# A change to a kernel

A Trainium2 kernel in Tile. Each change is traced through the code before it is run; then its result is given, and at the end why.

## The inputs

From the reference program:

~~~python
D_MODEL = 1024
BATCH = 1
SEQ = 1024
DEPTH = 2
CHUNK = 64
N_EVEN = (DEPTH + 1) // 2
N_ODD = DEPTH // 2
EPS = 1e-6
LRU_WIDTH = D_MODEL // 2
LRU_HEADS = 8
LRU_HEAD_DIM = LRU_WIDTH // LRU_HEADS
LRU_CONV = 4
LRU_C = 8.0
SCONV_WIDTH = D_MODEL // 2
SCONV_K = 3
EVEN_IN = 2 * LRU_WIDTH + 3 * SCONV_WIDTH
SPLIT_EVEN = (LRU_WIDTH, 2 * LRU_WIDTH, 2 * LRU_WIDTH + SCONV_WIDTH, 2 * LRU_WIDTH + 2 * SCONV_WIDTH)
EVEN_MIX = LRU_WIDTH + SCONV_WIDTH
POOL_WIDTH = D_MODEL // 2
POOL_WINDOWS = (2, 4, 8, 16)
POOL_GROUPS = len(POOL_WINDOWS)
POOL_GROUP = POOL_WIDTH // POOL_GROUPS
HGRN_WIDTH = D_MODEL // 2
HGRN_HEADS = 4
HGRN_DK = HGRN_WIDTH // HGRN_HEADS
HGRN_DV = HGRN_WIDTH // HGRN_HEADS
ODD_IN = POOL_WIDTH + 4 * HGRN_WIDTH
SPLIT_ODD = (POOL_WIDTH, POOL_WIDTH + HGRN_WIDTH, POOL_WIDTH + 2 * HGRN_WIDTH, POOL_WIDTH + 3 * HGRN_WIDTH)
ODD_MIX = POOL_WIDTH + HGRN_WIDTH
FFN_DIM = 256 * ((8 * D_MODEL // 3 + 255) // 256)
FFN_K = 3
~~~

The reference program's inputs, by name, type and shape:

~~~text
x: float32 [1, 1024, 1024]
g_mix: float32 [2, 1024]
g_ffn: float32 [2, 1024]
g_final: float32 [1024]
w_in_even: float32 [1, 1024, 2560]
w_out_even: float32 [1, 1024, 1024]
lru_conv_w: float32 [1, 4, 512]
lru_conv_b: float32 [1, 512]
lru_wa: float32 [1, 8, 64, 64]
lru_ba: float32 [1, 512]
lru_wi: float32 [1, 8, 64, 64]
lru_bi: float32 [1, 512]
lru_lambda: float32 [1, 512]
sconv_w: float32 [1, 3, 512]
w_in_odd: float32 [1, 1024, 2560]
w_out_odd: float32 [1, 1024, 1024]
pool_w: float32 [1, 4, 128, 128]
pool_scale: float32 [1, 512]
hgrn_lb_logits: float32 [1, 512]
hgrn_norm_g: float32 [1, 512]
ffn_w_up: float32 [2, 1024, 2816]
ffn_w_gate: float32 [2, 1024, 2816]
ffn_conv_w: float32 [2, 3, 2816]
ffn_conv_b: float32 [2, 2816]
ffn_w_down: float32 [2, 2816, 1024]
~~~

## The kernel

This version passes the check below.

~~~python
from contextlib import ExitStack, nullcontext
import numpy as np
import concourse.bass as bass
import concourse.tile as tile
from concourse import mybir
from concourse.masks import make_identity
from concourse._compat import with_exitstack
F32 = mybir.dt.float32
F32R = mybir.dt.float32r
U8 = mybir.dt.uint8
AF = mybir.ActivationFunctionType
ALU = mybir.AluOpType
P = 128
S = 1024
D = 1024
KT = D // P
FFN = 2816
NF = FFN // P
EPS = 1e-6
WIN = (2, 4, 8, 16)
LEVELS = (1, 2, 4, 8, 16, 32, 64)
CHUNKS = ((11, 11), (9, 9))
KODD = (3, 4, 5, 6, 2, 1, 0, 7)
NEVEN = tuple(t for i in range(4) for t in (i, 4 + i)) + tuple(t for i in range(4) for t in (8 + i, 16 + i, 12 + i))
ORDER = "H0 f2 g0 q1 O0 H1 q3 g1 q2 H2 f3 g2 O1 g3 H3 u2 O2 u3 P2 P3 u1 O3 P1 u0"
YAT = (3, 4, 7, 8)
_PCOLS = [
    ("g_mix", 16), ("g_ffn", 16), ("g_final", 8),
    ("lru_conv_w", 16), ("lru_conv_b", 4), ("lru_ba", 4), ("lru_bi", 4), ("lru_lambda", 4),
    ("sconv_w", 12), ("pool_scale", 4), ("hgrn_lb_logits", 4), ("hgrn_norm_g", 4),
    ("ffn_conv_w", 2 * 3 * NF), ("ffn_conv_b", 2 * NF),
]
PCOL = {}
_o = 0
for _n, _w in _PCOLS:
    PCOL[_n] = _o
    _o += _w
NPC = _o
@with_exitstack
def trunk_kernel(ctx, tc, xT, wie, wout, wio, wv, wug, wdn, wgate, wpool, params, masks, pinv, yT):
    nc = tc.nc
    cpool = ctx.enter_context(tc.tile_pool(name="cpool", bufs=1))
    rawp = ctx.enter_context(tc.tile_pool(name="rawp", bufs=3))
    whp = ctx.enter_context(tc.tile_pool(name="whp", bufs=5))
    qp = ctx.enter_context(tc.tile_pool(name="qp", bufs=41))
    pm = ctx.enter_context(tc.tile_pool(name="pm", bufs=3, space=bass.MemoryType.PSUM))
    pa = ctx.enter_context(tc.tile_pool(name="pa", bufs=2, space=bass.MemoryType.PSUM))
    dp = ctx.enter_context(tc.tile_pool(name="dp", bufs=1, space=bass.MemoryType.DRAM))
    V, A, G, T = nc.vector, nc.scalar, nc.gpsimd, nc.tensor
    prm = cpool.tile([P, NPC], F32, name="prm")
    nc.sync.dma_start(prm, params)
    def pc(name, i):
        c = PCOL[name] + i
        return prm[:, c:c + 1]
    def pcs(name, n):
        c = PCOL[name]
        return prm[:, c:c + n]
    ident = cpool.tile([P, P], F32, name="ident")
    make_identity(nc, ident)
    ones = cpool.tile([P, P], F32, name="ones")
    V.memset(ones, 1.0)
    ones_r = cpool.tile([P, P], F32R, name="ones_r")
    V.tensor_copy(ones_r, ones)
    warm = cpool.tile([P, 8], F32, name="warm")
    A.activation(warm, ones[:, :8], AF.Copy)
    wps = pa.tile([P, 4, P], F32, tag="aux", name="wps")
    for j in range(16):
        T.matmul(wps[:, j % 4, :], ones, ones, start=True, stop=True)
    V.tensor_copy(warm, wps[:, 0, :8])
    mhalf = cpool.tile([P, 8], F32, name="mhalf")
    V.memset(mhalf, -0.5)
    msk = cpool.tile([P, 15, P], U8, name="msk")
    xsp = dp.tile([D, S], F32, name="xsp")
    cnt = [0]
    def uid(s):
        cnt[0] += 1
        return f"{s}_{cnt[0]}"
    def wtile(s):
        return qp.tile([P, S], F32, tag="q", name=uid(s))
    class Halves:
        def __init__(self, s):
            self.t = [qp.tile([P, S], F32R, tag="q", name=uid(s)) for _ in range(2)]
        def __getitem__(self, key):
            p, a, c = key
            return self.t[a][p, c]
    def hltile(s):
        return Halves(s)
    def optile(s):
        return qp.tile([P, 2, 512], F32R, tag="q", name=uid(s))
    def split(dst, src, gcol=None):
        if gcol is None:
            A.activation(dst[:, 0, :], src, AF.Copy)
            V.tensor_tensor(dst[:, 1, :], src, dst[:, 0, :].bitcast(F32), ALU.subtract)
        else:
            A.activation(dst[:, 0, :], src, AF.Identity, scale=gcol)
            V.scalar_tensor_tensor(dst[:, 1, :], src, gcol, dst[:, 0, :].bitcast(F32), ALU.mult, ALU.subtract)
    def split2(dst, sl, src):
        A.activation(dst[:, 0, sl], src, AF.Copy)
        V.tensor_tensor(dst[:, 1, sl], src, dst[:, 0, sl].bitcast(F32), ALU.subtract)
    def rawtile():
        return rawp.tile([P, S], F32, tag="raw", name=uid("raw"))
    def wunit(src, cols):
        raw = rawtile()
        nc.sync.dma_start(raw[:, :cols], src)
        wt = whp.tile([P, 2, 512], F32R, tag="wh", name=uid("wh"))
        split(wt[:, :, :cols], raw[:, :cols])
        return wt
    def block(ws, rhs, parts, evac, prep=None, hooks=None, late=False):
        ps = {}
        nk = sum(parts)
        bounds = []
        k0 = 0
        for pt in parts:
            bounds.append((k0, k0 + pt))
            k0 += pt
        for bi, (k0, k1) in enumerate(bounds):
            if prep is not None:
                for k in range(k0, k1):
                    prep(k)
            for i, w in enumerate(ws):
                if k0 == 0:
                    ps[i] = pm.tile([P, 2, 512], F32, tag="ps", name=uid("ps"))
                if hooks and (bi, i) in hooks:
                    hooks[bi, i]()
                wt = wunit(w[:, k0 * P:k1 * P], (k1 - k0) * P)
                for n in range(2):
                    for k in range(k0, k1):
                        c = slice((k - k0) * P, (k - k0 + 1) * P)
                        for a, b in ((0, 0), (0, 1), (1, 0)):
                            T.matmul(ps[i][:, n, :], wt[:, a, c], rhs[k][:, b, n * 512:(n + 1) * 512],
                                     start=(k == 0 and a == 0 and b == 0), stop=(k == nk - 1 and a == 1))
                if k1 == nk and not late:
                    evac(i, ps[i].rearrange("p a b -> p (a b)"))
        if late:
            for i in range(len(ws)):
                evac(i, ps[i].rearrange("p a b -> p (a b)"))
    def stat_add(ss, i, x):
        if i == 0:
            A.activation(ss[:, :S], x[:, :S], AF.Square)
        else:
            sq = wtile("sq")
            A.activation(sq[:, :S], x[:, :S], AF.Square)
            V.tensor_tensor(ss[:, :S], ss[:, :S], sq[:, :S], ALU.add)
    def norm_cols(ss):
        ms = cpool.tile([P, 8], F32, tag="ms", bufs=2, name=uid("ms"))
        for hf in range(2):
            pt = pa.tile([P, 4, P], F32, tag="aux", name=uid("pst"))
            for j in range(4):
                c = (hf * 4 + j) * P
                T.matmul(pt[:, j, :], ss[:, c:c + P], ones, start=True, stop=True)
            V.tensor_scalar(ms[:, hf * 4:hf * 4 + 4], pt[:, :, 0], 1.0 / D, EPS, ALU.mult, ALU.add)
        rc = cpool.tile([P, 8], F32, tag="rc", bufs=2, name=uid("rc"))
        G.tensor_tensor(rc, ms, mhalf, ALU.pow)
        return rc
    def norm_bcast(rc):
        dg = wtile("dg")
        V.tensor_tensor(dg[:, :S].rearrange("p (a b) -> p a b", b=P), ident[:, None, :].broadcast_to((P, 8, P)),
                        rc[:, :, None].broadcast_to((P, 8, P)), ALU.mult)
        dh = hltile("dh")
        split(dh, dg[:, :S])
        rb = cpool.tile([P, S], F32, tag="rb", name=uid("rb"))
        for hf in range(2):
            sl = slice(hf * 512, hf * 512 + 512)
            pb = pa.tile([P, 512], F32, tag="aux", name=uid("psb"))
            for b in range(2):
                T.matmul(pb, ones_r, dh[:, b, sl], start=(b == 0), stop=(b == 1))
            A.activation(rb[:, sl], pb, AF.Copy)
        return rb
    def load_x(src, i):
        t = wtile("x")
        nc.sync.dma_start(t[:, :S], src[i * P:(i + 1) * P, :])
        return t
    def col4(s):
        return cpool.tile([P, 4], F32, name=s)
    def small_tables():
        lam = pcs("lru_lambda", 4)
        ab, nab, e, den, s1, s2, acc, cc, ncc = (col4(n) for n in
                                               ("ab", "nab", "e1", "den", "s1", "s2", "acc", "cc", "ncc"))
        ec = col4("ec")
        V.memset(ec, float(np.e))
        V.scalar_tensor_tensor(ab, lam, -1.0, lam, ALU.mult, ALU.max)
        V.tensor_scalar(nab, ab, -1.0, 0.0, ALU.mult, ALU.add)
        G.tensor_tensor(e, ec, nab, ALU.pow)
        V.tensor_scalar(den, e, 1.0, 2.0, ALU.mult, ALU.add)
        V.reciprocal(den, den)
        V.tensor_tensor(s1, e, den, ALU.mult)
        V.tensor_tensor(s2, s1, s1, ALU.mult)
        V.memset(acc, 1.0 / 17.0)
        for d in (15, 13, 11, 9, 7, 5, 3, 1):
            V.tensor_tensor(acc, acc, s2, ALU.mult)
            V.tensor_scalar(acc, acc, 1.0, 1.0 / d, ALU.mult, ALU.add)
        V.tensor_tensor(acc, acc, s1, ALU.mult)
        V.tensor_scalar(den, lam, -1.0, 0.0, ALU.mult, ALU.max)
        V.scalar_tensor_tensor(acc, acc, 2.0, den, ALU.mult, ALU.add)
        V.tensor_scalar(cc, acc, 8.0, 0.0, ALU.mult, ALU.add)
        V.tensor_scalar(ncc, acc, -8.0, 0.0, ALU.mult, ALU.add)
        lg = pcs("hgrn_lb_logits", 4)
        d0, pe, pr, lb, ol = (col4(n) for n in ("d0", "pe", "pr", "lb", "ol"))
        V.tensor_tensor(d0, lg, lg, ALU.subtract)
        A.activation(pe, d0, AF.Exp)
        V.reciprocal(pr, pe)
        V.tensor_tensor(pr, pr, pe, ALU.mult)
        V.tensor_tensor(lb, pr, pr, ALU.subtract)
        V.tensor_scalar(ol, lb, -1.0, 1.0, ALU.mult, ALU.add)
        return cc, ncc, lb, ol
    def op(ops, pr, j, src, gcol=None):
        ops[pr, j] = optile("op")
        split(ops[pr, j], src, gcol)
    def build_lo(ops, j, lo, g):
        ta = wtile("ta")
        b12, n1 = ta[:, 0:512], ta[:, 512:S]
        op(ops, 1, j, lo[:, 0:512], g)
        A.activation(b12, lo[:, 512:S], AF.Copy, scale=g)
        V.scalar_tensor_tensor(n1, lo[:, 0:512], g, b12, ALU.mult, ALU.subtract)
        op(ops, 5, j, n1, -1.0)
        return b12, n1
    def build_hi(ops, j, lo_, hi, g2):
        b12, n1 = lo_
        x21, x22 = hi[:, 0:512], hi[:, 512:S]
        tb = wtile("tb")
        t2, t3 = tb[:, 0:512], tb[:, 512:S]
        stt = V.scalar_tensor_tensor
        def s6():
            stt(t2, x22, g2, n1, ALU.mult, ALU.add)
            op(ops, 6, j, t2)
        def s3():
            op(ops, 3, j, x22, g2)
        def s7():
            stt(t3, x22, g2, b12, ALU.mult, ALU.subtract)
            op(ops, 7, j, t3)
        def s2():
            op(ops, 2, j, x21, g2)
        def s4():
            stt(t3, x21, g2, t2, ALU.mult, ALU.subtract)
            op(ops, 4, j, t3)
        return [s6, s3, s7, s2, s4]
    def quad(w1, w2, np_, ops, fin, hooks=None):
        c = np_ * P
        raws = []
        early = tc.high_priority(offset=120) if hooks else nullcontext()
        with early:
            for w in (w1, w2):
                raw = rawtile()
                nc.sync.dma_start(raw[:, :2 * c], w)
                raws += [raw[:, 0:c], raw[:, c:2 * c]]
            a11, a12, a21, a22 = raws
            sa, sb = wtile("sa"), wtile("sb")
            s1, s3, s2, s4 = sa[:, 0:c], sa[:, 512:512 + c], sb[:, 0:c], sb[:, 512:512 + c]
            G.tensor_tensor(s1, a21, a22, ALU.add)
            G.tensor_tensor(s3, a11, a21, ALU.subtract)
            G.tensor_tensor(s2, a22, s3, ALU.subtract)
            G.tensor_tensor(s4, a12, s2, ALU.subtract)
        X = pa.tile([P, 512], F32, tag="aux", name=uid("X"))
        ZY = pm.tile([P, 2, 512], F32, tag="ps", name=uid("ZY"))
        Z, Y = ZY[:, 0, :], ZY[:, 1, :]
        r1, g = wtile("r1"), wtile("g")
        def mm(pr, src, bank, first):
            if hooks and pr in hooks:
                hooks[pr]()
            with tc.high_priority(offset=60) if hooks else nullcontext():
                wt = whp.tile([P, 2, 512], F32R, tag="wh", name=uid("wh"))
                split(wt[:, :, :c], src)
            for j in range(np_):
                for a, b in ((0, 0), (0, 1), (1, 0)):
                    T.matmul(bank, wt[:, a, j * P:j * P + P], ops[pr, j][:, b, :],
                             start=(first and j == 0 and a == 0 and b == 0), stop=(j == np_ - 1 and a == 1),
                             skip_group_check=not first)
        mm(1, a11, X, True)
        A.activation(r1[:, 0:512], X, AF.Copy)
        mm(5, s1, Y, True)
        A.activation(g[:, 0:512], Y, AF.Copy)
        mm(6, s2, X, False)
        A.activation(r1[:, 512:S], X, AF.Copy)
        mm(3, s4, Y, False)
        mm(7, s3, X, False)
        V.tensor_tensor(g[:, 512:S], X, g[:, 0:512], ALU.add)
        mm(2, a12, Z, True)
        V.tensor_tensor(r1, ZY.rearrange("p a b -> p (a b)"), r1, ALU.add)
        mm(4, a22, X, False)
        fin(r1, X, g)
    class Entry:
        def __init__(self, l):
            self.l, self.n, self.x, self.lo, self.ops = l, 0, {}, {}, {}
            self.ss = wtile("ss")
            self.store = [dp.tile([P, S], F32, tag=f"xsd{l}_{n}", name=f"xsd{l}_{n}") for n in range(8)]
        def done(self, n, x):
            nc.sync.dma_start(self.store[n], x)
            self.x[n] = x
            j = n % 4
            g = pc("g_ffn", 8 * self.l + n)
            if n < 4:
                self.lo[n] = build_lo(self.ops, n, x, g)
                self.stat(x)
                return
            steps = build_hi(self.ops, j, self.lo[j], x, g)
            if j == 3:
                self.rest = steps
                return
            for st in steps:
                st()
            self.stat(x)
        def stat(self, x):
            stat_add(self.ss, self.n, x)
            self.n += 1
    def ffn(l, ops, xsd, rb, hooks, last):
        asp = [dp.tile([P, S], F32, tag=f"asp{l}_{f}", name=f"asp{l}_{f}") for f in range(NF)]
        xs = [None] * 8
        def up_gate(f):
            def fin(u, X, g):
                r = rb()
                V.tensor_tensor(u, u, r, ALU.mult)
                V.tensor_tensor(g[:, 0:512], X, r[:, 0:512], ALU.mult)
                V.tensor_tensor(g[:, 512:S], g[:, 512:S], r[:, 512:S], ALU.mult)
                c = wtile("c")
                base = (l * 3) * NF + f
                A.activation(c, u, AF.Identity, scale=pc("ffn_conv_w", base + 2 * NF))
                for d in (2, 1):
                    V.scalar_tensor_tensor(c[:, d:S], u[:, 0:S - d], pc("ffn_conv_w", base + (2 - d) * NF), c[:, d:S],
                                           ALU.mult, ALU.add)
                A.activation(c, c, AF.Gelu_apprx_tanh, bias=pc("ffn_conv_b", l * NF + f))
                V.tensor_tensor(c, c, g, ALU.mult)
                nc.sync.dma_start(asp[f], c)
            quad(wug[l, 0, f], wug[l, 1, f], 4, ops, fin, hooks if f == 0 else None)
        for f in range(NF):
            up_gate(f)
        def load(src, s):
            t = wtile(s)
            nc.sync.dma_start(t, src)
            return t
        def halves(f):
            y = hltile("a")
            split(y, load(asp[f], "al"))
            return y
        f0 = 0
        for nk in CHUNKS[l]:
            ys = [halves(f) for f in range(f0, f0 + nk)]
            cols = slice(f0 * P, (f0 + nk) * P)
            parts = [4] * (nk // 4) + ([nk % 4] if nk % 4 else [])
            for ns in ((0, 4, 1), (5,), (2,), (6,), (3,), (7,)):
                if f0 == 0:
                    for n in ns:
                        xs[n] = load(xsd[n], "x")
                def dacc(i, ps):
                    x = xs[ns[i]]
                    V.tensor_tensor(x, x, ps, ALU.add)
                block([wdn[l, n][:, cols] for n in ns], ys, parts, dacc)
            f0 += nk
        if last:
            wfin = [wdn[l, n][:, f0 * P:NF * P] for n in range(8)]
            final_down(xs, [halves(f) for f in range(f0, NF)], wfin, [down_weights(wfin, 0)])
        return xs
    def down_weights(ws, n2):
        t = hltile("wd")
        for j in range(2):
            w = ws[2 * n2 + j]
            raw = rawtile()
            nc.sync.dma_start(raw[:, :w.shape[1]], w)
            split2(t, slice(j * 512, j * 512 + w.shape[1]), raw[:, :w.shape[1]])
        return t
    def final_down(xs, ys, ws, wts):
        nk = len(ys)
        wts += [down_weights(ws, n2) for n2 in (1, 2, 3)]
        chunks = ((0, 512), (512, 256), (768, 256))
        st = {}
        def mms(ps, n, ks, sl):
            for k in ks:
                o = (n % 2) * 512 + k * P
                for a, b in ((0, 0), (0, 1), (1, 0)):
                    T.matmul(ps, wts[n // 2][:, a, o:o + P], ys[k][:, b, sl],
                             start=(k == 0 and a == 0 and b == 0), stop=(k == nk - 1 and a == 1))
        def acc(c, n, ps):
            c0, w = chunks[c]
            x = xs[n][:, c0:c0 + w]
            V.tensor_tensor(x, x, ps, ALU.add)
            if n == 0:
                st[c] = wtile("ss")
                A.activation(st[c][:, :w], x, AF.Square)
                return
            sq = wtile("sq")
            A.activation(sq[:, :w], x, AF.Square)
            if n == 7:
                st[c, "sq"] = sq
            else:
                V.tensor_tensor(st[c][:, :w], st[c][:, :w], sq[:, :w], ALU.add)
        def rstd1(c):
            nt = chunks[c][1] // P
            pt = pa.tile([P, 4, P], F32, tag="aux", name=uid("pst"))
            for j in range(nt):
                js = slice(j * P, j * P + P)
                T.matmul(pt[:, j, :], st[c][:, js], ones, start=True, stop=False)
                T.matmul(pt[:, j, :], st[c, "sq"][:, js], ones, start=False, stop=True)
            ms = cpool.tile([P, 8], F32, tag="ms", bufs=2, name=uid("ms"))
            V.tensor_scalar(ms[:, :nt], pt[:, :nt, 0], 1.0 / D, EPS, ALU.mult, ALU.add)
            rc = cpool.tile([P, 8], F32, tag="rc", bufs=2, name=uid("rc"))
            G.tensor_tensor(rc[:, :nt], ms[:, :nt], mhalf[:, :nt], ALU.pow)
            st[c, "rc"] = rc
        def rstd2(c):
            w = chunks[c][1]
            rc = st[c, "rc"]
            pb = pa.tile([P, 4, P], F32, tag="aux", name=uid("psb"))
            for j in range(w // P):
                T.matmul(pb[:, j, :], rc[:, j:j + 1].broadcast_to((P, P)), ident, start=True, stop=True)
            pb = pb.rearrange("p a b -> p (a b)")[:, :w]
            st[c, "rb"] = wtile("rb")
            A.activation(st[c, "rb"][:, :w], pb, AF.Copy)
            st[c, "ps"] = pb if c == 2 else st[c, "rb"][:, :w]
        def out(c, n0, nn):
            c0, w = chunks[c]
            y = wtile("y")
            for n in range(n0, n0 + nn):
                x = xs[n][:, c0:c0 + w]
                o = y[:, (n - n0) * w:(n - n0 + 1) * w]
                if (n // 2) % 2 == 0 or c == 2 and n < 6:
                    V.scalar_tensor_tensor(o, x, pc("g_final", n), st[c, "ps"], ALU.mult, ALU.mult)
                else:
                    A.activation(x, x, AF.Copy, scale=pc("g_final", n))
                    G.tensor_tensor(o, x, st[c, "rb"][:, :w], ALU.mult)
            nc.sync.dma_start(yT[n0 * P:(n0 + nn) * P, c0:c0 + w].rearrange("(n p) t -> p n t", p=P),
                              y[:, :nn * w].rearrange("p (n t) -> p n t", t=w))
        sl = slice(0, 512)
        pss = {}
        for n in range(6):
            if n % 2 == 0:
                pss[n // 2] = pm.tile([P, 2, 512], F32, tag="ps", name=uid("ps"))
            mms(pss[n // 2][:, n % 2, :], n, range(nk - 1), sl)
        for n in range(6):
            mms(pss[n // 2][:, n % 2, :], n, (nk - 1,), sl)
            acc(0, n, pss[n // 2][:, n % 2, :])
        for n in (6, 7):
            ps = pm.tile([P, 2, 512], F32, tag="ps", name=uid("ps"))
            mms(ps[:, 0, :], n, range(nk), sl)
            acc(0, n, ps[:, 0, :])
        for c in (1, 2):
            c0, w = chunks[c]
            for n in range(8):
                ps = pm.tile([P, 2, 512], F32, tag="ps", name=uid("ps"))
                if n == 2:
                    rstd1(c - 1)
                if n == 4:
                    rstd2(c - 1)
                mms(ps[:, 0, :w], n, range(nk), slice(c0, c0 + w))
                acc(c, n, ps[:, 0, :w])
                if c == 1 and n >= 4:
                    out(0, n - 4, 1)
                elif c == 2:
                    out(0, 4 + n, 1) if n < 4 else out(1, 2 * n - 8, 2)
        rstd1(2)
        rstd2(2)
        for n in (0, 2, 6, 4):
            out(2, n, 2)
    def out_proj(l, ys, load, entry, hooks=None):
        xs = {}
        def ev(n, ps):
            V.tensor_tensor(xs[n], xs[n], ps, ALU.add)
            entry.done(n, xs[n])
        for ns in ((0, 4, 1), (5,), (2,), (6,), (3,), (7,)):
            for n in ns:
                xs[n] = load(n)
            block([wout[l, n] for n in ns], ys, (4, 4), lambda i, ps: ev(ns[i], ps),
                  hooks=hooks if ns[0] == 0 else None)
    xs, hs = [], []
    rs, tabs = {}, {}
    def he1():
        wraw = wtile("wraw")
        nc.sync.dma_start(wraw[:, :S], wgate)
        tabs["wa"] = hltile("wa")
        split(tabs["wa"], wraw[:, :S])
        tabs["t"] = small_tables()
    def he2():
        rs["r2"] = wtile("r2")
        A.activation(rs["r2"][:, :S], rs["rb"], AF.Square)
    ys = [None] * 8
    st = {}
    def ev_xa(i, ps):
        if i == 0:
            he2()
        rb = rs["rb"]
        xa = wtile("xa")
        V.tensor_tensor(xa, ps, rb, ALU.mult)
        st["xa", i] = xa
    def xa_conv(i):
        xa = st.pop(("xa", i))
        xc = wtile("xc")
        A.activation(xc, xa, AF.Identity, scale=pc("lru_conv_w", 12 + i), bias=pc("lru_conv_b", i))
        for j in range(3):
            d = 3 - j
            V.scalar_tensor_tensor(xc[:, d:S], xa[:, 0:S - d], pc("lru_conv_w", 4 * j + i), xc[:, d:S],
                                   ALU.mult, ALU.add)
        xh = hltile("xch")
        split(xh, xc[:, :S])
        st["xc", i] = xc, xh
    def lru(i):
        xc, xh = st.pop(("xc", i))
        gates = []
        for g, bn in ((0, "lru_ba"), (1, "lru_bi")):
            gt = wtile("gate")
            for n in range(2):
                pg = pa.tile([P, 512], F32, tag="aux", name=uid("pg"))
                o = (g * 4 + i) * P
                for a, b in ((0, 0), (0, 1), (1, 0)):
                    T.matmul(pg, tabs["wa"][:, a, o:o + P], xh[:, b, n * 512:n * 512 + 512],
                             start=(a == 0 and b == 0), stop=(a == 1))
                A.activation(gt[:, n * 512:n * 512 + 512], pg, AF.Sigmoid, bias=pc(bn, i))
            gates.append(gt)
        r, ig = gates
        th = wtile("th")
        A.activation(th[:, :S], r[:, :S], AF.Tanh, scale=tabs["t"][0][:, i:i + 1])
        A.activation(r[:, :S], r[:, :S], AF.Exp, scale=tabs["t"][1][:, i:i + 1])
        V.tensor_tensor(ig[:, :S], ig[:, :S], xc[:, :S], ALU.mult)
        A.activation(xc[:, :S], r[:, :S], AF.Square)
        V.scalar_tensor_tensor(th[:, :S], xc[:, :S], 1.0, th[:, :S], ALU.add, ALU.mult)
        A.activation(th[:, :S], th[:, :S], AF.Sqrt)
        V.memset(th[:, 0:1], 1.0)
        V.tensor_tensor(ig[:, :S], ig[:, :S], th[:, :S], ALU.mult)
        V.tensor_tensor_scan(th[:, :S], r[:, :S], ig[:, :S], 0.0, ALU.mult, ALU.add)
        st["h"] = th
    def ev_ga(i, ps):
        ga = wtile("ga")
        V.tensor_tensor(ga[:, :S], ps, rs["rb"], ALU.mult)
        st["ga", i] = ga
    def ya_out(i):
        ga = st.pop(("ga", i))
        lru(i)
        A.activation(ga[:, :S], ga[:, :S], AF.Gelu_apprx_tanh)
        th = st["h"]
        V.tensor_tensor(th[:, :S], th[:, :S], ga[:, :S], ALU.mult)
        y = hltile("ya")
        split(y, th[:, :S])
        ys[i] = y
    def ev_hb(i, ps):
        t = wtile("hb")
        V.tensor_tensor(t[:, :S], ps, rs["r2"][:, :S], ALU.mult)
        st["hb"] = t
    def ev_cg(i, ps):
        t = st["hb"]
        p = wtile("p")
        V.tensor_tensor(p, ps, t, ALU.mult)
        A.activation(t, p, AF.Identity, scale=pc("sconv_w", 8 + i))
        for j in range(2):
            d = 2 - j
            V.scalar_tensor_tensor(t[:, d:S], p[:, 0:S - d], pc("sconv_w", 4 * j + i), t[:, d:S], ALU.mult, ALU.add)
        V.tensor_tensor(t[:, :S], t[:, :S], rs["rb"], ALU.mult)
    def ev_bg(i, ps):
        t = st["hb"]
        V.tensor_tensor(t[:, :S], ps, t[:, :S], ALU.mult)
        y = hltile("yb")
        split(y, t[:, :S])
        ys[4 + i] = y
    seq = []
    for i in range(4):
        seq += [(ev_xa, i), (ev_ga, i)]
    for i in range(4):
        seq += [(ev_hb, i), (ev_cg, i), (ev_bg, i)]
    seq = [(fn, i, t) for t, (fn, i) in enumerate(seq)]
    head = seq[:3]
    ss0 = wtile("ss")
    ps3 = [pm.tile([P, 2, 512], F32, tag="ps", name=uid("ps")) for _ in head]
    wts = []
    def prep(k):
        x = wtile("x")
        h = hltile("h")
        nh = 2 if k == 0 else 1
        raw = rawtile()
        wt = whp.tile([P, 2, 512], F32R, tag="wh", name=uid("wh"))
        for q in range(nh):
            sl = slice(q * S // nh, (q + 1) * S // nh)
            nc.sync.dma_start(x[:, sl], xT[k * P:(k + 1) * P, sl])
            if q == 0:
                nc.sync.dma_start(raw[:, :384].rearrange("p (t c) -> p t c", c=P),
                                  wie[0:3, :, k * P:(k + 1) * P].rearrange("t p c -> p t c"))
                A.activation(wt[:, 0, :384], raw[:, :384], AF.Copy)
            A.activation(h[:, 0, sl], x[:, sl], AF.Identity, scale=pc("g_mix", k))
            if q == 0:
                V.tensor_tensor(wt[:, 1, :384], raw[:, :384], wt[:, 0, :384].bitcast(F32), ALU.subtract)
            V.scalar_tensor_tensor(h[:, 1, sl], x[:, sl], pc("g_mix", k), h[:, 0, sl].bitcast(F32),
                                   ALU.mult, ALU.subtract)
        xs.append(x)
        hs.append(h)
        wts.append(wt)
    def head_mm(k, i):
        for n in range(2):
            for a, b in ((0, 0), (0, 1), (1, 0)):
                T.matmul(ps3[i][:, n, :], wts[k][:, a, i * P:i * P + P], hs[k][:, b, n * 512:n * 512 + 512],
                         start=(k == 0 and a == 0 and b == 0), stop=(k == KT - 1 and a == 1))
    prep(0)
    prep(1)
    for k in range(KT):
        if k + 2 < KT:
            prep(k + 2)
        for m in {5: (5, 6), 6: (7,), 7: ()}.get(k, (k,)):
            stat_add(ss0, m, xs[m])
        for i in range(3):
            if k == KT - 2 and i == 0:
                rs["rc"] = norm_cols(ss0)
            if k == KT - 1 and i == 2:
                rs["rb"] = norm_bcast(rs["rc"])
                he1()
            head_mm(k, i)
    for i in range(3):
        head[i][0](head[i][1], ps3[i].rearrange("p a b -> p (a b)"))
    xa_conv(0)
    xa_conv(1)
    cc, ncc, lb, ol = tabs["t"]
    for fn, i, t in seq[3:]:
        block([wie[t]], hs, (4, 4), lambda _, ps: fn(i, ps))
        if fn is ev_xa:
            xa_conv(i)
        if t in YAT:
            ya_out(YAT.index(t))
    def ffn_layer(l, entry, last=False):
        box = {}
        def h1():
            box["rc"] = norm_cols(entry.ss)
        def h2():
            box["rb"] = norm_bcast(box["rc"])
        s6, s3, s7, s2, s4 = entry.rest
        def last_stat():
            s7()
            entry.stat(entry.x[7])
        def cols():
            s2()
            h1()
        hooks = {5: s6, 6: s3, 3: last_stat, 7: cols, 2: s4, 4: h2}
        return ffn(l, entry.ops, entry.store, lambda: box["rb"], hooks, last)
    entry = Entry(0)
    out_proj(0, ys, lambda n: load_x(xT, n), entry)
    xs = ffn_layer(0, entry)
    def pairs(t):
        return t[:, :S].rearrange("p (c o t) -> p c o t", o=2, t=P)
    def parts(t):
        v = t.rearrange("p (c o t) -> p c o t", o=2, t=P)
        return v[:, :, 0, :], v[:, :, 1, ::-1]
    hs = []
    ss = wtile("ss")
    for i in range(KT):
        h = hltile("h")
        g = pc("g_mix", KT + i)
        for o in range(2):
            xv = parts(xs[i][:, :S])[o]
            hi, lo = (pairs(h[:, a, :])[:, :, o, :] for a in range(2))
            A.activation(hi, xv, AF.Identity, scale=g)
            V.scalar_tensor_tensor(lo, xv, g, hi.bitcast(F32), ALU.mult, ALU.subtract)
        hs.append(h)
    for i in range(KT):
        sq = ss if i == 0 else wtile("sq")
        for o in range(2):
            A.activation(pairs(sq)[:, :, o, :], parts(xs[i][:, :S])[o], AF.Square)
        if i > 0:
            V.tensor_tensor(ss[:, :S], ss[:, :S], sq[:, :S], ALU.add)
    for i in range(8):
        nc.sync.dma_start(xsp[i * P:(i + 1) * P, :], xs[i][:, :S])
    wp_sb = cpool.tile([P, 4, P], F32, tag="gw", name="wp_sb")
    nc.sync.dma_start(wp_sb, wpool)
    pinv_sb = cpool.tile([P, 4, 16], F32, name="pinv_sb")
    nc.sync.dma_start(pinv_sb, pinv)
    for j0, j1 in ((0, 8), (8, 15)):
        mf = wtile("mf")
        nc.sync.dma_start(mf[:, :(j1 - j0) * P], masks[:, j0 * P:j1 * P])
        V.tensor_copy(msk[:, j0:j1, :], mf[:, :(j1 - j0) * P].rearrange("p (a b) -> p a b", b=P))
    od = {}
    def ho1():
        od["rc"] = norm_cols(ss)
    def ho2():
        od["rb"] = norm_bcast(od["rc"])
    vt = []
    def vslice(c, hd):
        o = (c % 2) * 512 + hd * P
        return vt[c // 2][:, o:o + P]
    ys = [None] * 8
    hst = {}
    def ev_q(i, ps):
        q = wtile("q")
        rp = od["rb"].rearrange("p (c o t) -> p c o t", o=2, t=P)
        pp = ps.rearrange("p (c o t) -> p c o t", o=2, t=P)
        for o in range(2):
            V.tensor_tensor(pairs(q)[:, :, 1 - o, :], pp[:, :, o, :], rp[:, :, o, :], ALU.mult)
        hst[i, "q"] = q
    def ev_f(i, ps):
        z = wtile("fz")
        V.tensor_tensor(z[:, :S], ps, od["rb"], ALU.mult)
        f = wtile("f")
        A.activation(f[:, :S], z[:, :S], AF.Sigmoid)
        A.activation(z[:, :S], z[:, :S], AF.Sigmoid, scale=-1.0)
        V.tensor_scalar(f[:, :S], f[:, :S], ol[:, i:i + 1], lb[:, i:i + 1], ALU.mult, ALU.add)
        V.tensor_scalar(z[:, :S], z[:, :S], ol[:, i:i + 1], 0.0, ALU.mult, ALU.add)
        hst[i, "f"] = f
        hst[i, "k"] = z
    def ev_g(i, ps):
        g = wtile("g")
        V.tensor_tensor(g[:, :S], ps, od["rb"], ALU.mult)
        sg = wtile("sg")
        A.activation(sg[:, :S], g[:, :S], AF.Sigmoid)
        V.scalar_tensor_tensor(g[:, :S], g[:, :S], pc("hgrn_norm_g", i), sg[:, :S], ALU.mult, ALU.mult)
        hst[i, "g"] = g
    def hgrn(hd):
        q, f, kl = (hst.pop((hd, n)) for n in "qfk")
        qr = wtile("qr")
        qp, fp, rp, kp = pairs(q), pairs(f), pairs(qr), pairs(kl)
        for o in range(2):
            V.tensor_tensor(rp[:, :, 1 - o, :], qp[:, :, 1 - o, :], fp[:, :, o, :], ALU.mult)
        at = wtile("at")
        ap = pairs(at)
        G.memset(at[:, :S], 0.0)
        def tile_of(t, c, odd_first=False):
            c = c ^ 1 if odd_first else c
            return t[:, c * P:c * P + P]
        for hf in range(2):
            pl = pa.tile([P, 4, P], F32, tag="aux", name=uid("pl"))
            for j in range(4):
                c = hf * 4 + j
                T.matmul(pl[:, j, :], tile_of(kl, c), tile_of(q, c, True), start=True, stop=True)
            dst = at[:, hf * 512:hf * 512 + 512].rearrange("p (a b) -> p a b", b=P)
            V.copy_predicated(dst, msk[:, 14, None, :].broadcast_to((P, 4, P)), pl)
        ft = wtile("ft")
        mt = wtile("mt")
        fcur = f[:, :S]
        off = 0
        def halves(x, h):
            return x.rearrange("p c (b z i) -> p c b z i", z=2, i=h)
        for li, h in enumerate(LEVELS):
            nt = P // h
            m = mt[:, (li % 2) * 512:(li % 2) * 512 + 512].rearrange("p (c t) -> p c t", t=P)
            m5 = halves(m, h)
            k5 = [halves(kp[:, :, o, :], h) for o in range(2)]
            r5 = [halves(rp[:, :, 1 - o, :], h) for o in range(2)]
            f5 = fcur.rearrange("p (c o b z) -> p c o b z", c=4, o=2, z=2)
            for o in range(2):
                V.tensor_copy(m5[:, :, :, o, :], k5[o][:, :, :, o, :])
            pl = pa.tile([P, 4, P], F32, tag="aux", name=uid("pl"))
            for c in range(4):
                r = qr[:, c * 2 * P:(c + 1) * 2 * P]
                r = bass.AP(tensor=r.tensor, offset=r.offset,
                            ap=[list(r.ap[0]), [2 * h, nt // 2], [h + P, 2], [1, h]])
                T.matmul(pl[:, c, :], m[:, c, :], r, start=True, stop=True)
            for o in range(2):
                V.copy_predicated(ap[:, :, o, :], msk[:, 2 * li + o, None, :].broadcast_to((P, 4, P)), pl)
                fb = [f5[:, :, o, :, z, None].broadcast_to((P, 4, nt // 2, h)) for z in range(2)]
                x = r5[o][:, :, :, 1 - o, :]
                V.tensor_tensor(x, x, fb[o], ALU.mult)
                x = k5[o][:, :, :, o, :]
                V.tensor_tensor(x, x, fb[1 - o], ALU.mult)
            nb = S // (2 * h)
            f2 = fcur.rearrange("p (b two) -> p b two", two=2)
            fn = ft[:, off:off + nb]
            V.tensor_tensor(fn, f2[:, :, 0], f2[:, :, 1], ALU.mult)
            fcur = fn
            off += nb
        ktr = wtile("ktr")
        for hf in range(2):
            pl = pa.tile([P, 4, P], F32, tag="aux", name=uid("pk"))
            for j in range(4):
                c = slice((hf * 4 + j) * P, (hf * 4 + j + 1) * P)
                T.transpose(pl[:, j, :], kl[:, c], ident)
            A.activation(ktr[:, hf * 512:hf * 512 + 512], pl.rearrange("p a b -> p (a b)"), AF.Copy)
        sst = wtile("sst")
        for hf in range(2):
            pl = pa.tile([P, 4, P], F32, tag="aux", name=uid("pu"))
            js = range(4) if hf == 0 else range(3)
            for j in js:
                c = hf * 4 + j
                T.matmul(pl[:, j, :], ktr[:, c * P:c * P + P], vslice(c, hd), start=True, stop=True)
            for j in js:
                c = hf * 4 + j
                dst = sst[:, (c + 1) * P:(c + 2) * P] if c < 7 else None
                if c == 0:
                    A.activation(dst, pl[:, j, :], AF.Copy)
                else:
                    V.scalar_tensor_tensor(dst, sst[:, c * P:c * P + P], fcur[:, c:c + 1], pl[:, j, :],
                                           ALU.mult, ALU.add)
        o = wtile("o")
        sq = wtile("sqo")
        for hf in range(2):
            po = pa.tile([P, 4, P], F32, tag="aux", name=uid("po"))
            for j in range(4):
                c = hf * 4 + j
                T.matmul(po[:, j, :], at[:, c * P:c * P + P], vslice(c, hd), start=True, stop=(c == 0))
                if c > 0:
                    T.matmul(po[:, j, :], tile_of(qr, c, True), sst[:, c * P:c * P + P], start=False, stop=True)
            A.activation(o[:, hf * 512:hf * 512 + 512], po.rearrange("p a b -> p (a b)"), AF.Copy)
        A.activation(sq[:, :S], o[:, :S], AF.Square)
        ms = cpool.tile([P, 8], F32, tag="ms", bufs=2, name=uid("ms"))
        V.tensor_reduce(ms, sq[:, :S].rearrange("p (a b) -> p a b", b=P), mybir.AxisListType.X, ALU.add)
        V.tensor_scalar(ms, ms, 1.0 / P, EPS, ALU.mult, ALU.add)
        rr = cpool.tile([P, 8], F32, tag="rr", bufs=2, name=uid("rr"))
        G.tensor_tensor(rr, ms, mhalf, ALU.pow)
        o3 = o[:, :S].rearrange("p (a b) -> p a b", b=P)
        V.tensor_tensor(o3, o3, rr[:, :, None].broadcast_to((P, 8, P)), ALU.mult)
        hst[hd, "o"] = o
    def hgrn_out(hd):
        o, g = hst.pop((hd, "o")), hst.pop((hd, "g"))
        ydt = wtile("ydt")
        for hf in range(2):
            po = pa.tile([P, 4, P], F32, tag="aux", name=uid("pt"))
            for j in range(4):
                c = hf * 4 + j
                T.transpose(po[:, j, :], o[:, c * P:c * P + P], ident)
            gp = g[:, hf * 512:hf * 512 + 512].rearrange("p (c o t) -> p c o t", o=2, t=P)
            po = po.rearrange("p (c o) t -> p c o t", o=2)
            dp_ = parts(ydt[:, hf * 512:hf * 512 + 512])
            for o2 in range(2):
                V.tensor_tensor(dp_[o2], po[:, :, o2, :], gp[:, :, o2, :], ALU.mult)
        y = hltile("yd")
        split(y, ydt[:, :S])
        ys[KODD.index(4 + hd)] = y
    def ev_u(i, ps):
        win = WIN[i]
        u = wtile("pu")
        rp = od["rb"].rearrange("p (c o t) -> p c o t", o=2, t=P)
        pp = ps.rearrange("p (c o t) -> p c o t", o=2, t=P)
        for o in range(2):
            V.tensor_tensor(parts(u[:, :S])[o], pp[:, :, o, :], rp[:, :, o, :], ALU.mult)
        cur = u
        d = 1
        while d < win:
            nx = wtile("pl")
            V.tensor_copy(nx[:, :d], cur[:, :d])
            V.tensor_tensor(nx[:, d:S], cur[:, d:S], cur[:, 0:S - d], ALU.add)
            cur = nx
            d *= 2
        V.tensor_tensor(cur[:, :16], cur[:, :16], pinv_sb[:, i, :], ALU.mult)
        V.scalar_tensor_tensor(cur[:, 16:S], cur[:, 16:S], 1.0 / win, u[:, 16:S], ALU.mult, ALU.subtract)
        V.tensor_tensor(cur[:, :16], cur[:, :16], u[:, :16], ALU.subtract)
        hst["pool", i] = cur
    def pool_mm(i):
        cur = hst.pop(("pool", i))
        y = hltile("yc")
        for n in range(2):
            sl = slice(n * 512, n * 512 + 512)
            pg = pa.tile([P, 512], F32, tag="aux", name=uid("pp"))
            T.matmul(pg, wp_sb[:, i, :], cur[:, sl], start=True, stop=True)
            A.activation(y[:, 0, sl], pg, AF.Copy, scale=pc("pool_scale", i))
            V.scalar_tensor_tensor(y[:, 1, sl], pg, pc("pool_scale", i), y[:, 0, sl].bitcast(F32),
                                   ALU.mult, ALU.subtract)
        ys[KODD.index(i)] = y
    def run(fn, i, t):
        block([wio[t]], hs, (4, 4), lambda _, ps: fn(i, ps))
    head = ((ev_f, 0, 8), (ev_q, 0, 4), (ev_f, 1, 9))
    block([wio[t] for _, _, t in head], hs, (4, 4), lambda i, ps: head[i][0](head[i][1], ps),
          hooks={(0, 2): ho1, (1, 1): ho2}, late=True)
    wvh = []
    for k2 in range(4):
        t = hltile("wv")
        for j in range(2):
            raw = rawtile()
            nc.sync.dma_start(raw[:, :512], wv[:, 2 * k2 + j, :])
            split2(t, slice(j * 512, j * 512 + 512), raw[:, :512])
        wvh.append(t)
    vt += [wtile("v") for _ in range(4)]
    pv = {}
    for tts in ((0, 1, 2), (3,)):
        for k0, k1 in ((0, 4), (4, 8)):
            for t2 in tts:
                if k0 == 0:
                    pv[t2] = pm.tile([P, 2, 512], F32, tag="ps", name=uid("ps"))
                for q in range(2):
                    tsl = slice((2 * t2 + q) * P, (2 * t2 + q + 1) * P)
                    for k in range(k0, k1):
                        for a, b in ((0, 0), (0, 1), (1, 0)):
                            T.matmul(pv[t2][:, q, :], hs[k][:, a, tsl],
                                     wvh[k // 2][:, b, (k % 2) * 512:(k % 2) * 512 + 512],
                                     start=(k == 0 and a == 0 and b == 0), stop=(k == 7 and a == 1))
                if k1 == 8:
                    for q in range(2):
                        A.activation(vt[t2][:, q * 512:q * 512 + 512], pv[t2][:, q, :], AF.Copy,
                                     scale=od["rc"][:, 2 * t2 + q:2 * t2 + q + 1])
    step = {"q": lambda i: run(ev_q, i, 4 + i), "f": lambda i: run(ev_f, i, 8 + i), "g": lambda i: run(ev_g, i, 12 + i),
            "u": lambda i: run(ev_u, i, i), "H": hgrn, "O": hgrn_out, "P": pool_mm}
    for w in ORDER.split():
        step[w[0]](int(w[1]))
    entry = Entry(1)
    out_proj(1, ys, lambda n: load_x(xsp, n), entry, {(0, 2): lambda: pool_mm(0)})
    ffn_layer(1, entry, True)
def _layout(inp):
    a = {k: np.asarray(v) for k, v in inp.items()}
    f = np.float32
    def tiles(w):
        k, n = w.shape
        return np.ascontiguousarray(w.reshape(k // P, P, n // P, P).transpose(2, 1, 0, 3)).reshape(n // P, P, k)
    out = {}
    out["xT"] = np.ascontiguousarray(a["x"][0].T)
    out["wie"] = tiles(a["w_in_even"][0])[list(NEVEN)]
    out["wout"] = np.stack([tiles(a["w_out_even"][0]),
                            tiles(a["w_out_odd"][0].reshape(KT, P, D)[list(KODD)].reshape(D, D))])
    wo = a["w_in_odd"][0]
    out["wio"] = tiles(np.concatenate([wo[:, :1536], wo[:, 2048:]], axis=1))
    out["wv"] = np.ascontiguousarray(wo[:, 1536:2048].reshape(KT, P, 512).transpose(1, 0, 2))
    out["wug"] = np.stack([np.stack([tiles(a["ffn_w_up"][l]), tiles(a["ffn_w_gate"][l])]) for l in range(2)])
    out["wdn"] = np.stack([tiles(a["ffn_w_down"][l]) for l in range(2)])
    g = np.zeros((P, 2, 4, P), f)
    for gi, nm in enumerate(("lru_wa", "lru_wi")):
        w = a[nm][0]
        for h in range(8):
            o = (h % 2) * 64
            g[o:o + 64, gi, h // 2, o:o + 64] = w[h]
    out["wgate"] = g.reshape(P, 8 * P)
    out["wpool"] = np.ascontiguousarray(a["pool_w"][0].transpose(1, 0, 2))
    cols = [a[n].reshape(-1, P).T for n, _ in _PCOLS]
    out["params"] = np.ascontiguousarray(np.concatenate(cols, axis=1))
    s = np.arange(P)[:, None]
    t = np.arange(P)[None, :]
    m = np.zeros((P, 15, P), f)
    for li, h in enumerate(LEVELS):
        m[:, 2 * li] = (s // (2 * h) == t // (2 * h)) & ((s // h) % 2 == 0) & ((t // h) % 2 == 1)
        m[:, 2 * li + 1] = m[:, 2 * li].T
    m[:, 14] = s == t
    out["masks"] = m.reshape(P, 15 * P)
    pi = np.zeros((P, 4, 16), f)
    for i, w in enumerate(WIN):
        pi[:, i] = (f(1.0) / np.minimum(np.arange(1, 17), w).astype(f))[None]
    out["pinv"] = pi
    return out
_INS = ["xT", "wie", "wout", "wio", "wv", "wug", "wdn", "wgate", "wpool", "params", "masks", "pinv"]
def kernel(**inputs):
    import concourse.bacc as _bacc
    from concourse.bass_utils import run_bass_kernel_spmd as _run
    lay = _layout(inputs)
    nc = _bacc.Bacc("TRN2", target_bir_lowering=False, num_devices=1)
    arrays, args = {}, []
    for name in _INS:
        a = lay[name]
        arrays[f"in_{name}_dram"] = a
        args.append(nc.dram_tensor(f"in_{name}_dram", a.shape, mybir.dt.from_np(a.dtype), kind="ExternalInput").ap())
    args.append(nc.dram_tensor("out_0_dram", (D, S), F32, kind="ExternalOutput").ap())
    with tile.TileContext(nc) as tc:
        trunk_kernel(tc, *args)
    r = _run(nc, [arrays], core_ids=[0])
    return np.ascontiguousarray(r.results[0]["out_0_dram"].T)[None]
~~~

## The check

Each version is built for the chip and then run in the instruction-level simulator with its race detector on. The run must end, and the outputs must be finite and agree with the reference within bounds. A version can fail by a data race, a semaphore race, a deadlock, NaN or inf, wrong values, a read of memory that it has not written, or a refusal by the build. The simulator fills memory that was never written with NaN and refuses most reads of bytes that still belong to an earlier tile. Tile gives a tile its slot at its first write; tiles of one tag take their slots in the order in which the code first writes them, while other ready work may be reordered; a deadlock over slots is found when the kernel is built.

## Change 1, to the kernel above

~~~diff
--- before.py
+++ after.py
@@ -40,9 +40,10 @@
 def trunk_kernel(ctx, tc, xT, wie, wout, wio, wv, wug, wdn, wgate, wpool, params, masks, pinv, yT):
     nc = tc.nc
     cpool = ctx.enter_context(tc.tile_pool(name="cpool", bufs=1))
-    rawp = ctx.enter_context(tc.tile_pool(name="rawp", bufs=3))
+    rawp = ctx.enter_context(tc.tile_pool(name="rawp", bufs=6))
     whp = ctx.enter_context(tc.tile_pool(name="whp", bufs=5))
-    qp = ctx.enter_context(tc.tile_pool(name="qp", bufs=41))
+    hp = ctx.enter_context(tc.tile_pool(name="hp", bufs=26))
+    wp = ctx.enter_context(tc.tile_pool(name="wp", bufs=15))
     pm = ctx.enter_context(tc.tile_pool(name="pm", bufs=3, space=bass.MemoryType.PSUM))
     pa = ctx.enter_context(tc.tile_pool(name="pa", bufs=2, space=bass.MemoryType.PSUM))
     dp = ctx.enter_context(tc.tile_pool(name="dp", bufs=1, space=bass.MemoryType.DRAM))
@@ -76,17 +77,20 @@
         cnt[0] += 1
         return f"{s}_{cnt[0]}"
     def wtile(s):
-        return qp.tile([P, S], F32, tag="q", name=uid(s))
+        return wp.tile([P, S], F32, tag="w", name=uid(s))
     class Halves:
         def __init__(self, s):
-            self.t = [qp.tile([P, S], F32R, tag="q", name=uid(s)) for _ in range(2)]
+            self.t = [hp.tile([P, S], F32R, tag="h", name=uid(s)) for _ in range(2)]
         def __getitem__(self, key):
             p, a, c = key
             return self.t[a][p, c]
     def hltile(s):
         return Halves(s)
-    def optile(s):
-        return qp.tile([P, 2, 512], F32R, tag="q", name=uid(s))
+    class Pair(Halves):
+        def __init__(self, *t):
+            self.t = t
+    def optile(s, pool, tag):
+        return pool.tile([P, 2, 512], F32R, tag=tag, name=uid(s))
     def split(dst, src, gcol=None):
         if gcol is None:
             A.activation(dst[:, 0, :], src, AF.Copy)
@@ -98,7 +102,7 @@
         A.activation(dst[:, 0, sl], src, AF.Copy)
         V.tensor_tensor(dst[:, 1, sl], src, dst[:, 0, sl].bitcast(F32), ALU.subtract)
     def rawtile():
-        return rawp.tile([P, S], F32, tag="raw", name=uid("raw"))
+        return rawp.tile([P, 512], F32, tag="raw", name=uid("raw"))
     def wunit(src, cols):
         raw = rawtile()
         nc.sync.dma_start(raw[:, :cols], src)
@@ -156,7 +160,7 @@
         dg = wtile("dg")
         V.tensor_tensor(dg[:, :S].rearrange("p (a b) -> p a b", b=P), ident[:, None, :].broadcast_to((P, 8, P)),
                         rc[:, :, None].broadcast_to((P, 8, P)), ALU.mult)
-        dh = hltile("dh")
+        dh = Pair(*(wp.tile([P, S], F32R, tag="w", name=uid("dh")) for _ in range(2)))
         split(dh, dg[:, :S])
         rb = cpool.tile([P, S], F32, tag="rb", name=uid("rb"))
         for hf in range(2):
@@ -204,7 +208,7 @@
         V.tensor_scalar(ol, lb, -1.0, 1.0, ALU.mult, ALU.add)
         return cc, ncc, lb, ol
     def op(ops, pr, j, src, gcol=None):
-        ops[pr, j] = optile("op")
+        ops[pr, j] = optile("op", *((wp, "w") if pr in (2, 4) and j == 3 else (hp, "h")))
         split(ops[pr, j], src, gcol)
     def build_lo(ops, j, lo, g):
         ta = wtile("ta")
@@ -234,15 +238,15 @@
             stt(t3, x21, g2, t2, ALU.mult, ALU.subtract)
             op(ops, 4, j, t3)
         return [s6, s3, s7, s2, s4]
-    def quad(w1, w2, np_, ops, fin, hooks=None):
+    def quad(w1, w2, np_, ops, fin, hooks=None, freed=None):
         c = np_ * P
         raws = []
         early = tc.high_priority(offset=120) if hooks else nullcontext()
         with early:
             for w in (w1, w2):
-                raw = rawtile()
-                nc.sync.dma_start(raw[:, :2 * c], w)
-                raws += [raw[:, 0:c], raw[:, c:2 * c]]
+                for q in range(2):
+                    raws.append(rawtile()[:, 0:c])
+                    nc.sync.dma_start(raws[-1], w[:, q * c:(q + 1) * c])
             a11, a12, a21, a22 = raws
             sa, sb = wtile("sa"), wtile("sb")
             s1, s3, s2, s4 = sa[:, 0:c], sa[:, 512:512 + c], sb[:, 0:c], sb[:, 512:512 + c]
@@ -265,6 +269,8 @@
                     T.matmul(bank, wt[:, a, j * P:j * P + P], ops[pr, j][:, b, :],
                              start=(first and j == 0 and a == 0 and b == 0), stop=(j == np_ - 1 and a == 1),
                              skip_group_check=not first)
+            if freed and pr != 4:
+                freed()
         mm(1, a11, X, True)
         A.activation(r1[:, 0:512], X, AF.Copy)
         mm(5, s1, Y, True)
@@ -320,20 +326,26 @@
                 A.activation(c, c, AF.Gelu_apprx_tanh, bias=pc("ffn_conv_b", l * NF + f))
                 V.tensor_tensor(c, c, g, ALU.mult)
                 nc.sync.dma_start(asp[f], c)
-            quad(wug[l, 0, f], wug[l, 1, f], 4, ops, fin, hooks if f == 0 else None)
-        for f in range(NF):
-            up_gate(f)
+            quad(wug[l, 0, f], wug[l, 1, f], 4, ops, fin, hooks if f == 0 else None,
+                 (lambda: first.append(halves(len(first)))) if f == NF - 1 else None)
         def load(src, s):
             t = wtile(s)
             nc.sync.dma_start(t, src)
             return t
         def halves(f):
-            y = hltile("a")
-            split(y, load(asp[f], "al"))
-            return y
+            al = hp.tile([P, S], F32, tag="h", name=uid("al"))
+            nc.gpsimd.dma_start(al, asp[f])
+            hi = hp.tile([P, S], F32R, tag="h", name=uid("a"))
+            A.activation(hi, al, AF.Copy)
+            V.tensor_tensor(al.bitcast(F32R), al, hi.bitcast(F32), ALU.subtract)
+            return Pair(hi, al.bitcast(F32R))
+        first = []
+        for f in range(NF):
+            up_gate(f)
         f0 = 0
         for nk in CHUNKS[l]:
-            ys = [halves(f) for f in range(f0, f0 + nk)]
+            ys = first + [halves(f) for f in range(f0 + len(first), f0 + nk)]
+            first = []
             cols = slice(f0 * P, (f0 + nk) * P)
             parts = [4] * (nk // 4) + ([nk % 4] if nk % 4 else [])
             for ns in ((0, 4, 1), (5,), (2,), (6,), (3,), (7,)):
~~~

### Trace

1. Hunks in order.
 - (a) `rawp` 3→6 bufs; `qp` (41) becomes `hp` 26, tag "h", and `wp` 15, tag "w".
 - (b) `wtile` goes to "w", `Halves` to "h"; new `Pair`; `optile` takes pool and tag.
 - (c) `rawtile` shrinks to [P,512].
 - (d) `dh` in `norm_bcast` becomes two F32R tiles of "w".
 - (e) `op` puts (2,3) and (4,3) in "w", the rest in "h".
 - (f) `quad` loads four raw tiles and calls `freed` after every product but 4.
 - (g) `up_gate` passes `freed` when f == 21; `halves` loads by `nc.gpsimd.dma_start` into "h" and subtracts in place; `first` feeds the first chunk.

2. Space. 26+15 = 41 slots of 4096 bytes, as before. rawp: 6×2048 = 12288 = 3×4096. No growth.

3. Do all raw users fit 512 columns? `wunit`: parts are at most 4, so 512. `prep`: 384. `wv`: 512. `down_weights`: layer 1 uses 18 of 22 tiles, leaving 4·128 = 512. `quad`: c = 512. All fit. The order a11, a12, a21, a22 is w1 halves then w2 halves, as the unpacking expects. One quad holds 4 of 6 raw slots; the next needs 4, obtained from 2 spare plus a11 and a21, whose last readers (mm 1, the G ops) need no later raw tile.

4. Even input phase, tag "h". `hs` 16, `wa` 2, `xch0/1` 4 → 22. ya0 after xch0 frees: 22. xch2: 24. ya1 after xch1: 24. xch3: 26. ya2 replaces xch2 and ya3 replaces xch3: 26; then wa goes: 24. yb0 (t=10): 26. yb1 (t=13) needs 28. Is that a deadlock? An `hs` tile frees after the matmuls of t=19. Those need raw, wh and pm slots, and pm is freed by evacuations such as `V.tensor_tensor(t[:, :S], ps, t[:, :S], ALU.mult)`, which write "w" tiles only. The split into yb1 waits while that other work is scheduled. Held "w" meanwhile: r2, hb1, hb2, hb3 and p, 5 of 15. No edge leads from t=19's matmuls back to yb1, so it resolves.

5. Earlier "w" in that phase: ss, about four x, sq, dg, dh×2, wraw, well under 15; later r2, ga, two xc, two gates, th, about 8. No pressure.

6. `out_proj`, tag "h". ys hold 16, leaving 10. done(0) takes 2, done(4) takes 5, done(1) takes 2: 9. done(5) takes the tenth at `s6` and waits at `s3`. ys free after block 7's matmuls. Those need pm slots, freed by `V.tensor_tensor(xs[n], xs[n], ps, ALU.add)`, which needs the x tiles of "w". The "w" tiles held by blocked ops are ss, x5, tb1, x2, ta2, x6, tb2, x3, ta3, x7 (10); ta1 can finish because `s7`'s stt does not need an "h" slot. With a transient sq that is 11, or 12 counting ta1. Under 15, so block 7 runs, ys free and the ops continue.

7. Operands held through the FFN: products 1, 5, 6, 3, 7 × 4 = 20, plus 2 and 4 × 3 = 6, total 26. That is exactly the "h" pool. Does anything else in the FFN want "h" before release? `norm_bcast` was the only one, and `dh = Pair(*(wp.tile(...` moved it out.

8. "w" in quad f=0: r1, g, sa, sb, ss, x7, ta3, tb3, sq, the two ops, dg, dh×2 come to 14 even if all overlapped. c is written only after. Other f: sa, sb, r1, g, c plus 2 ops = 7.

9. Last f (21). After mm 1 ops[1,0..3] have had their last reader, so 4 slots free and `halves(0)` takes 2. mm 5, 6, 3, 7 free 4 each and mm 2 frees 3; six calls take 12 of 23. Names: `halves` and `first` are both bound before the loop that calls `up_gate`. asp[0..5] were stored by f = 0..5 into DRAM tiles, so the read has a tracked producer. The Trainium skill says queue position does not order two DMAs and a completion wait is needed; here the dependency of the DRAM tile supplies that wait across the sync and gpsimd queues.

10. Chunks. Layer 0: `first` 6 + halves 6..10 = 11, 22 slots; the next 11 reuse slots as the first chunk's last block frees them. Layer 1: 6+3 = 9, then 9, then 4 pairs plus 4 `wd` pairs = 16. `first = []` stops a repeat: chunk 2 starts at f0. "w" there holds 8 x tiles, as `al` left it. Releases of old ys need only x accumulators already loaded.

11. In-place subtract: `V.tensor_tensor(al.bitcast(F32R), al, hi.bitcast(F32), ALU.subtract)`. A reads al first, and the write-after-read is on the same tile. Output and input name the same bytes; two inputs exclude the two-port mode that makes shifted overlap unsafe, and here there is no shift. The matmul reads bytes last written through an F32R output, so lo carries the same rounding as before. The load is F32 to F32, no cast. Would the builder object that the DMA also wrote these bytes as F32? The Trainium skill does not say; the printed lines show the rounding producer after it. This stays a small open risk.

12. Odd phase, "h". hs 16 + wv 8 = 24; wv frees with the v matmuls. yd0, yd1, yd2 → 22, P2 24, P3 26, then O3 wants 28. The last `hs` readers are u0's matmuls, needing a pm slot freed by an earlier evacuation such as u2's, which is ahead of O3. P1 may hold an aux bank, but u0's matmuls use none. No cycle.

13. Odd phase, "w". v4, f0, k0, q0, f1, k1 = 9; H0: qr, at 11; q0 leaves, mt, ft 12. H2 is the tightest: v4, f2, k2, o1, q3, g1, q2 = 10; qr, at 12; q2 leaves, mt, ft 13; later ktr, sst, o, sq stay at 13 or less. O1: v4, o1, q3, g1, o2, f3, k3, g2, ydt = 13. H3 13. Pool steps add at most 3 to 4. Under 15.

14. `final_down`, "w": xs 8. c=0: ss, sq, the kept sq: 10. At c=1, n=1: ss1 and a transient sq: 12. `rstd1(0)` frees two; rb0, sq, y: 12. c=2: rb0, ss1, kept sq, ss2 = 12, plus sq and y = 14 before `rstd1(1)` at n=2 frees ss1 and its sq. Any further y waits for a store that completes alone. Fits.

15. `Pair` and indexing: `split(dh, dg)` uses `dst[:, 0, :]`, resolved by the inherited `__getitem__` to `self.t[a][p, c]`; the generator fills two tiles. `rhs[k][:, b, ...]` on a bitcast [P,S] view is two-dimensional indexing. Closed.

16. Weighing. The slot counts are tight but each overrun (yb1, op 11, O3) is freed by matmuls independent of the waiting tile. The riskiest new access is the matmul read of `al.bitcast(F32R)`, closed by the V write through that view. The remaining doubts are a builder objection to that view and the scheduler at the tight counts. The forecast is a pass.

Verdict before the run: it passes the check (chance of passing: 82 in 100).

### Result

The version passed the check. It also gave the right result on a Trainium2 chip.

## Why change 1 passed

A near version deadlocked:

~~~text
DeadlockException: Deadlock detected!
Tile raw_363_2701 (needed by I-2702, InstDMACopy from kernel.py::249) is waiting for a slot of tag 'raw' of pool 'rawp' (bufs=6); all of that tag's slots are held by raw_343_2559, raw_344_2561, raw_345_2563, raw_346_2565, raw_361_2697, raw_362_2699.
[cut]
~~~

From that version to this one:

~~~diff
--- before.py
+++ after.py
@@ -161,5 +161,5 @@
         V.tensor_tensor(dg[:, :S].rearrange("p (a b) -> p a b", b=P), ident[:, None, :].broadcast_to((P, 8, P)),
                         rc[:, :, None].broadcast_to((P, 8, P)), ALU.mult)
-        dh = hltile("dh")
+        dh = Pair(*(wp.tile([P, S], F32R, tag="w", name=uid("dh")) for _ in range(2)))
         split(dh, dg[:, :S])
         rb = cpool.tile([P, S], F32, tag="rb", name=uid("rb"))
@@ -242,5 +242,5 @@
         c = np_ * P
         raws = []
-        early = nullcontext() if hooks else nullcontext()
+        early = tc.high_priority(offset=120) if hooks else nullcontext()
         with early:
             for w in (w1, w2):
@@ -262,5 +262,5 @@
             if hooks and pr in hooks:
                 hooks[pr]()
-            with nullcontext() if hooks else nullcontext():
+            with tc.high_priority(offset=60) if hooks else nullcontext():
                 wt = whp.tile([P, 2, 512], F32R, tag="wh", name=uid("wh"))
                 split(wt[:, :, :c], src)
@@ -328,5 +328,5 @@
                 nc.sync.dma_start(asp[f], c)
             quad(wug[l, 0, f], wug[l, 1, f], 4, ops, fin, hooks if f == 0 else None,
-                 (lambda: first.append(halves(len(first)))) if False else None)
+                 (lambda: first.append(halves(len(first)))) if f == NF - 1 else None)
         def load(src, s):
             t = wtile(s)
~~~

The place most likely to break is layer 0's `quad` at f=0. Its operands fill pool `hp` exactly: products 1, 5, 6, 3 and 7 take 20, products 2 and 4 take 6, with (2,3) and (4,3) in `wp`. They stay until f=21. Hook 4 then runs `norm_bcast`, and `fin` needs its `rb`. The line `dh = Pair(*(wp.tile(...` keeps those two halves out of "h".

The near version used `dh = hltile("dh")`, so it needed two more "h" slots that only the last quad would free.

Its message names `raw`, a downstream wait. Counting `uid` calls puts raw_343 to raw_346 at f=1 and raw_361 to raw_363 at f=2. Without `rb`, f=0 cannot write `c`. First writes in tag "w" keep code order, so f=1's `sa` and `sb` wait behind `c`. All four f=1 raws are still to be read by the `G.tensor_tensor` sums, so f=2 finds only two slots. The missing priorities and early `halves` play no part in this chain; restoring only them was not run. The rule on first writes comes from the stated check, the counts from the code.

The trace in hindsight. The forecast was right. Step 7 decided it: 26 operands fill "h", and `dh` was moved out; step 8's 14 of 15 "w" slots also recounts. Step 16 nevertheless names `al.bitcast(F32R)` as the riskiest access, not `dh`.

Step 13 is false in one number: "g2, ydt = 13". Its list sums to 12: four v tiles plus o1, q3, g1, o2, f3, k3, g2 and ydt. The limit of 15 still holds. Step 14 has a like slip: at c=0 it gives 10 for eight x tiles plus ss, sq and the kept sq, which sum to 11; that too is under 15.

The result settles two doubts: the builder accepts the F32R view in step 11, and the scheduler resolves the tight waits of steps 4, 6 and 12. Step 11's doubt rested on unseen builder behaviour, and the trace said so.

To carry over. When one tile pool is split in two, count the tiles held across a whole loop in each new pool, then check that every temporary needed before their release draws from a pool with room.
